# A change to a kernel

A Trainium2 kernel in raw Bass for eight cores. Each change is traced through the code before it is run; then its result is given, and at the end why.

## The inputs

From the reference program:

~~~python
D_MODEL = 1024
BATCH = 4
SEQ = 8192
DEPTH = 1
N_META = 16
GLA_HEADS = 4
GLA_DK = D_MODEL // 2
GLA_DV = D_MODEL
GLA_DKH = GLA_DK // GLA_HEADS
GLA_DVH = GLA_DV // GLA_HEADS
GLA_RANK = 16
GATE_TAU = 16.0
CHUNK = 64
META_PAD = CHUNK - N_META
CONF_CH = D_MODEL
CONF_K = 31
D_FF = 2816
FFN_K = 3
IN_WIDTHS = (GLA_DK, GLA_DK, GLA_DV, GLA_DV, GLA_RANK, 2 * CONF_CH, D_MODEL, D_MODEL)
N_IN = sum(IN_WIDTHS)
RMS_EPS = 1e-6
LN_EPS = 1e-5
def setup_inputs(seed: int = 0) -> dict:
    key = jax.random.key(seed)
    ks = jax.random.split(key, 24)
    nrm = lambda k, shape, s: jax.random.normal(k, shape, jnp.float32) * s
    return {
        "x": nrm(ks[0], (BATCH, SEQ, D_MODEL), 1.0),
        "meta_tokens": nrm(ks[1], (N_META, D_MODEL), 1.0),
        "norm_mix_g": 1.0 + nrm(ks[2], (DEPTH, D_MODEL), 0.02),
        "w_in": nrm(ks[3], (DEPTH, D_MODEL, N_IN), D_MODEL ** -0.5),
        "w_alpha_up": nrm(ks[4], (DEPTH, GLA_RANK, GLA_DK), GLA_RANK ** -0.5),
        "b_alpha": nrm(ks[5], (DEPTH, GLA_DK), 0.1),
        "gla_norm_g": 1.0 + nrm(ks[6], (DEPTH, GLA_DV), 0.02),
        "w_gla_o": nrm(ks[7], (DEPTH, GLA_DV, D_MODEL), GLA_DV ** -0.5),
        "conf_dw_w": nrm(ks[8], (DEPTH, CONF_K, CONF_CH), CONF_K ** -0.5),
        "conf_dw_b": nrm(ks[9], (DEPTH, CONF_CH), 0.02),
        "conf_ln_g": 1.0 + nrm(ks[10], (DEPTH, CONF_CH), 0.02),
        "conf_ln_b": nrm(ks[11], (DEPTH, CONF_CH), 0.02),
        "w_conf_o": nrm(ks[12], (DEPTH, CONF_CH, D_MODEL), CONF_CH ** -0.5),
        "w_out": nrm(ks[13], (DEPTH, D_MODEL, D_MODEL), D_MODEL ** -0.5),
        "norm_ffn_g": 1.0 + nrm(ks[14], (DEPTH, D_MODEL), 0.02),
        "w_up": nrm(ks[15], (DEPTH, D_MODEL, 2 * D_FF), D_MODEL ** -0.5),
        "ffn_dw_w": nrm(ks[16], (DEPTH, FFN_K, D_FF), FFN_K ** -0.5),
        "ffn_dw_b": nrm(ks[17], (DEPTH, D_FF), 0.02),
        "w_down": nrm(ks[18], (DEPTH, D_FF, D_MODEL), D_FF ** -0.5),
        "final_norm_g": 1.0 + nrm(ks[19], (D_MODEL,), 0.02),
    }
~~~

## The kernel

This version passes the check below. Parts that the changes do not touch are left out, as marked.

~~~python
import numpy as np
from contextlib import ExitStack
import concourse.bass as bass
import concourse.mybir as mybir
from concourse.bass_utils import run_bass_kernel_spmd
F32 = mybir.dt.float32
BF16 = mybir.dt.bfloat16
AF = mybir.ActivationFunctionType
ALU = mybir.AluOpType
D = 1024
NB = 3
TTM = NB * 128
# ... lines 13 to 17 left out
NR = 3 * NFQ
MR = NR // 2
# ... lines 20 to 23 left out
NPSUM = 8
PB = 4
PT = PB * 128
R_FG, R_G1, R_GG, R_CB, R_LG, R_LB, R_G2, R_CW, R_BA, R_FF = 0, 1, 2, 3, 4, 5, 6, 7, 38, 39
NROW = 64
# ... lines 29 to 32 left out
class Banks:
# ... lines 34 to 38 left out
    def take(self, *name, hold=False):
        while self.nxt in self.held:
            self.nxt = (self.nxt + 1) % NPSUM
        b = self.nxt
        self.nxt = (b + 1) % NPSUM
        if hold:
            self.held.add(b)
        u = Bank(b, self.count[b])
        self.count[b] += 1
        self.at[name] = u
        return u
    def free(self, u):
        self.held.discard(u.b)
def build_program(npre_blocks, nfull_blocks):
    nc = bass.Bass("TRN2", target_bir_lowering=False)
    dt = lambda name, shape, dtype, kind: nc.dram_tensor(name, shape, dtype, kind=kind).ap()
    xp = dt("xp", [max(npre_blocks, 1) * 128, D], F32, "ExternalInput")
# ... lines 56 to 71 left out
    ti_d = dt("conv_ti", [MR + 2, 256], F32, "ExternalInput")
    tw_d = dt("conv_tw", [NROW, NR], F32, "ExternalInput")
    identf_d = dt("identf", [128, 128], F32, "ExternalInput")
    mask_d = dt("cmask", [128, 128], F32, "ExternalInput")
# ... lines 76 to 124 left out
    assert npre_blocks % PB == 0 and nfull_blocks % NB == 0
    NPT = npre_blocks // PB
# ... lines 127 to 133 left out
    with ExitStack() as stack:
        sb = lambda name, shape, dtype: stack.enter_context(nc.sbuf_tensor(name, shape, dtype))
        sem = lambda name: stack.enter_context(nc.semaphore(name))
# ... lines 137 to 141 left out
        colv = sb("colv", [128, 8, NROW], F32)
# ... lines 143 to 148 left out
        Ti = sb("Ti", [MR + 2, 2, 128], BF16)
        WT = sb("WT", [MR, 2, D], F32)
# ... lines 151 to 155 left out
        with ExitStack() as pre:
            psbuf = lambda name, shape, dtype: pre.enter_context(nc.sbuf_tensor(name, shape, dtype))
            px = [psbuf(f"px{i}", [128, PB, D], F32) for i in range(2)]
            pxn = [psbuf(f"pxn{i}", [128, PB, D], BF16) for i in range(4)]
            pF = psbuf("pF", [128, 8, PT], BF16)
# ... lines 161 to 163 left out
            pkt = psbuf("pkt", [128, 4, PT], BF16)
            pkT = psbuf("pkT", [128, PB, 512], BF16)
            pae = psbuf("pae", [128, 4, PT], F32)
            pcum = psbuf("pcum", [128, 4, PT], F32)
            palr = psbuf("palr", [16, PT], BF16)
            pone = psbuf("pone", [128, PT], F32)
            pnb = psbuf("pnb", [128, 2, 4], F32)
            identf = psbuf("identf_s", [128, 128], F32)
            maskt = psbuf("maskt", [128, 128], F32)
            Tw = psbuf("Tw", [NROW, NR], F32)
# ... lines 174 to 176 left out
        Mb = pxn[NPT % 4]
# ... lines 178 to 188 left out
        Yb = [sb(f"Yb{i}", [MR + 2, 2, D], BF16) for i in range(2)]
# ... lines 190 to 206 left out
        psb = [stack.enter_context(nc.psum_tensor(f"ps{i}", [128, 512], F32)) for i in range(NPSUM)]
        filled = [sem(f"filled{i}") for i in range(NPSUM)]
        drained = [sem(f"drained{i}") for i in range(NPSUM)]
        piece_in = [sem(f"piece_in{i}") for i in range(NSLOT)]
        half_read = sem("half_read")
        cast_done = [sem(f"cast_done{i}") for i in range(ncast)]
        wau_in = sem("wau_in")
        cst_in = sem("cst_in")
        mask_in = sem("mask_in")
        fg_in = sem("fg_in")
        rows_zero = sem("rows_zero")
        identb_done = sem("identb_done")
        misc_done = sem("misc_done")
        mask4_done = sem("mask4_done")
        ones_done = sem("ones_done")
# ... lines 222 to 227 stand in the diff
        pscan_done = sem("pscan_done")
        pnb_done = sem("pnb_done")
        pw_done = sem("pw_done")
        Sbf0_done = sem("Sbf0_done")
        negb_done = sem("negb_done")
        trow_in = sem("trow_in")
        tab_in = sem("tab_in")
        blo_done = sem("blo_done")
        bias_kept = sem("bias_kept")
        bias_in = sem("bias_in")
        c0_done = sem("c0_done")
        x_in = [sem(f"x_in{i}") for i in range(2)]
        y_out = [sem(f"y_out{i}") for i in range(2)]
        x_sw = [sem(f"x_sw{i}") for i in range(2)]
# ... lines 242 to 273 left out
        U = P.at
# ... lines 275 to 282 left out
            return kt[:, m - 20, :]
        def cv(c, r_):
            return colv[:, c, r_:r_ + 1]
        def ffv(m, v_):
            s_, c = divmod(m, 8)
            return cv(c, R_FF + v_ * 3 + s_)
        vecs = hb[1]
        vrows = [(r_, 1, D, vin[nm][:, :]) for r_, nm in
                 [(R_G1, "norm_mix_g"), (R_GG, "gla_norm_g"), (R_CB, "conf_dw_b"), (R_LG, "conf_ln_g"),
                  (R_LB, "conf_ln_b"), (R_G2, "norm_ffn_g")]]
        vrows.append((R_CW, CK, D, cdw[:, :]))
        vrows.append((R_BA, 1, 512, vin["b_alpha"][:, :]))
        for v_ in range(4):
            src = fdw[v_:v_ + 1, :] if v_ < 3 else vin["ffn_dw_b"][:, :]
# ... lines 297 to 303 stand in the diff
        def empty(*name):
            u = U[name]
            return drained[u.b], u.n + 1
        def S_new(blk, h):
            return (S_done, 2 * blk + h // 2 + 1) if h % 2 == 0 else empty('dS', blk, h // 2)
        def prefix_over():
            return full('S', 3)
        def tensor_program(pe):
            seq = {'i': 0}
            def piece(name):
                i = seq['i']
                assert order[i] == pid[name], (name, i)
                seq['i'] = i + 1
                _, k, j = pieces[pid[name]]
                pe.wait_ge(piece_in[i % NSLOT], 16 * (i // NSLOT + 1))
                return wsl[i % NSLOT][:, 0:k * j].rearrange("p (k j) -> p k j", k=k)
            def take(*name, hold=False):
                u = P.take(*name, hold=hold)
                if u.n:
                    pe.wait_ge(drained[u.b], u.n)
                return u
            def wait_drained(*name):
                u = U[name]
                pe.wait_ge(drained[u.b], u.n + 1)
            def ws_matmul(u, wp, jc, src, TT):
                for k in range(8):
                    ins = pe.matmul(psb[u.b][:, 0:TT], wp[:, k, jc * 128:(jc + 1) * 128], src[:, k, 0:TT],
                                    start=(k == 0), stop=(k == 7))
                ins.then_inc(filled[u.b], 1)
            def ws_piece_done(u):
                piece_free.append((filled[u.b], u.n + 1))
            halves = {'n': 0}
            def as_group(tag, g, names, srcf, nb, nks):
                us = [take(*tag, b, hold=True) for b in range(nb)]
                kbase = 0
                for pi, nm in enumerate(names):
# ... lines 340 to 342 left out
                    for b in range(nb):
                        for kk in range(nk):
                            kc = kbase + kk
                            src = srcf(kc, b)
                            ins = pe.matmul(psb[us[b].b][:, 0:512], src[:, b * 128:(b + 1) * 128], wp[:, kk, :],
                                            start=(kc == 0), stop=(last and kk == nk - 1))
                        if last:
                            ins.then_inc(filled[us[b].b], 1)
                    if last:
                        piece_free.append((filled[us[-1].b], us[-1].n + 1))
# ... lines 353 to 359 left out
            def transposes(tag, g, nb, ready, rows=xn):
                pe.wait_ge(*ready)
                for cp in range(4):
                    u = take(tag, g, cp)
# ... lines 364 to 368 left out
                    ins.then_inc(filled[u.b], 1)
            def alpha_proj(g, TT):
                wp = piece('alr')
                u = take('alr', g)
# ... lines 373 to 377 left out
                ins.then_inc(filled[u.b], 1)
                ws_piece_done(u)
                wait_drained('alr', g)
                for h in range(4):
                    u = take('z', g, h)
                    pe.matmul(psb[u.b][:, 0:TT], wau[:, h * 128:(h + 1) * 128], alr_sb[:, 0:TT],
                              start=True, stop=True).then_inc(filled[u.b], 1)
            def k_proj(g, TT):
                for i in range(2):
                    wp = piece(('k', i))
                    for jc in range(2):
                        u = take('k', g, 2 * i + jc)
# ... lines 390 to 394 left out
            def kT_block(g, b):
                blk = NB * g + b
                u = take('kT', blk)
# ... lines 398 to 400 left out
                        wait_drained('k', g, h)
                for h in range(4):
                    ins = pe.transpose(pst[:, h * 128:(h + 1) * 128], kt[:, h, b * 128:(b + 1) * 128], identb[:, :])
                ins.then_inc(filled[u.b], 1)
            def state_block(g, b):
                blk = NB * g + b
                for hp in range(2):
                    u = take('dS', blk, hp)
                    if hp == 0:
                        wait_drained('kT', blk)
                        wait_drained('v', g, 0, b)
                        wait_drained('v', g, 1, b)
                    for hh in range(2):
                        h = 2 * hp + hh
# ... lines 415 to 431 stand in the diff
                else:
                    for h in range(4):
                        for n_ in range(2):
                            wait_drained('pM', NPT - 1, h, n_)
                for cp in range(4):
                    u = take('ptr', i, cp)
                    pst = psb[u.b][:, :].bitcast(BF16)
                    for c in (2 * cp, 2 * cp + 1):
                        for b in range(PB):
                            o_ = (c % 2) * PT + b * 128
                            ins = pe.transpose(pst[:, o_:o_ + 128], pxn[i % 4][:, b, c * 128:(c + 1) * 128], identb[:, :])
                    ins.then_inc(filled[u.b], 1)
            def p_alr(i):
                u = take('palr', i)
# ... lines 446 to 451 left out
                ins.then_inc(filled[u.b], 1)
            def p_z(i):
# ... lines 454 to 456 left out
                for h in range(4):
                    u = take('pz', i, h)
                    pe.matmul(psb[u.b][:, :], wau[:, h * 128:(h + 1) * 128], palr[:, :],
                              start=True, stop=True).then_inc(filled[u.b], 1)
            def p_k(i):
                for h in range(4):
                    u = take('pk', i, h)
# ... lines 464 to 466 left out
                    ins.then_inc(filled[u.b], 1)
            def p_kT(i):
                for h in range(4):
                    wait_drained('pk', i, h)
                for b in range(PB):
                    u = take('pkT', i, b)
# ... lines 473 to 475 left out
                    ins.then_inc(filled[u.b], 1)
            def p_M(i, half):
                if half == 0:
                    for b in range(PB):
                        wait_drained('pkT', i, b)
                for h in (2 * half, 2 * half + 1):
                    for n_ in range(2):
                        u = take('pM', i, h, n_)
                        for b in range(PB):
                            ins = pe.matmul(psb[u.b][:, :], pkT[:, b, h * 128:(h + 1) * 128],
                                            pxn[i % 4][:, b, n_ * 512:(n_ + 1) * 512], start=(b == 0), stop=(b == PB - 1))
                        ins.then_inc(filled[u.b], 1)
            def p_state():
                for gg in range(2):
                    us = [take('S', 2 * gg + hh, hold=True) for hh in range(2)]
                    if gg == 0:
                        for cp in range(4):
                            wait_drained('ptr', NPT, cp)
                    for kh in range(2):
                        wp = piece(('v', gg, kh))
                        for hh in range(2):
                            h = 2 * gg + hh
                            for kk in range(4):
                                kc = 4 * kh + kk
                                ins = pe.matmul(psb[us[hh].b][:, 0:256], pF[:, kc, h * 128:(h + 1) * 128],
                                                wp[:, kk, hh * 256:(hh + 1) * 256], start=(kc == 0), stop=(kc == 7))
                            if kh == 1:
                                ins.then_inc(filled[us[hh].b], 1)
                        if kh == 0:
                            ins.then_inc(half_read, 1)
                            halves['n'] += 1
                            piece_free.append((half_read, halves['n']))
                        else:
                            piece_free.append((filled[us[1].b], us[1].n + 1))
                    for u in us:
                        P.free(u)
            p_transposes(0)
# ... lines 513 to 519 stand in the diff
                    p_transposes(i + 1)
                    p_alr(i + 1)
                p_kT(i)
                p_M(i, 0)
            p_M(NPT - 1, 1)
            def head_transposes(ti):
                transposes('tru', ti, NB, (xn_done, 2 * NB * ti + NB))
            for ti in range(NFULL):
                g = ti
                TT = TTM
                if ti == 0:
                    head_transposes(0)
                    p_transposes(NPT)
                    p_state()
                    alpha_proj(0, TT)
                k_proj(g, TT)
                for i in range(2):
                    wp = piece(('q', i))
                    for jc in range(2):
                        u = take('q', g, 2 * i + jc)
# ... lines 540 to 546 left out
                def gates(nm, pieces_of):
                    for i in pieces_of:
                        wp = piece((nm, i))
                        for jc in range(2):
                            u = take(nm, g, 2 * i + jc)
                            ws_matmul(u, wp, jc, Fm[0], TT)
                        ws_piece_done(u)
                def gla_scores(b):
                    sl = slice(b * 128, (b + 1) * 128)
                    u = take('sc', g, b)
# ... lines 557 to 563 left out
                    ins.then_inc(filled[u.b], 1)
                def gla_out(b):
                    sl = slice(b * 128, (b + 1) * 128)
                    blk = NB * g + b
                    us = [take('o', blk, 0, hold=True), take('o', blk, 1, hold=True)]
# ... lines 569 to 572 left out
                    for h in range(4):
# ... lines 574 to 578 left out
                        if h % 2 == 1:
                            ins.then_inc(filled[u.b], 1)
# ... lines 581 to 583 left out
                def conv_to(b):
# ... lines 585 to 588 left out
                    for m in range(2):
                        for n_ in range(2):
                            u = take('cf', blk, m, n_)
# ... lines 592 to 594 left out
                            rows = slice(m * MR, (m + 1) * MR)
                            pe.matmul(psb[u.b][0:MR, :], Td[:, 0, rows], cb[:, blk % 4, cols], start=True, stop=False)
                            pe.matmul(psb[u.b][0:MR, :], Td[:, 1, rows], cb[:, (blk + 3) % 4, cols], start=False,
                                      stop=True).then_inc(filled[u.b], 1)
                def conv_from(b):
# ... lines 600 to 602 left out
                    for n_ in range(2):
                        u = take('cy', blk, n_)
# ... lines 605 to 608 left out
                        pe.matmul(psb[u.b][:, :], Ti[0:MR, 1, :], Yb[blk % 2][0:MR, 1, cols], start=False,
                                  stop=True).then_inc(filled[u.b], 1)
# ... lines 611 to 636 left out
                transposes('ctr', g, NB, (drained[u.b], u.n + 1), xc)
                for i in range(4):
                    wp = piece(('go', i))
                    for jc in range(2):
                        u = take('go', g, 2 * i + jc)
# ... lines 642 to 646 left out
                for i in range(4):
                    wp = piece(('co', i))
                    for jc in range(2):
                        u = take('co', g, 2 * i + jc)
# ... lines 651 to 662 left out
                for i in range(11):
# ... lines 664 to 668 left out
                    for jc in range(2):
                        u = take('ua', g, 2 * i + jc, hold=True)
# ... lines 671 to 674 left out
                    for jc in range(2):
                        u = take('ub', g, 2 * i + jc)
# ... lines 677 to 690 left out
        def scalar_program(act):
# ... lines 692 to 709 left out
            def evict_transposes(tag, g, nb, grow, dst):
                n_ = nb * 128
                for cp in (0, 2):
                    u = U[tag, g, cp]
                    pst = psb[u.b][:, :].bitcast(BF16)
                    act.activation(out=dst[:, 2 * cp, 0:n_], in_=pst[:, 0:n_], func=AF.Copy,
                                   scale=cv(2 * cp, grow))._wait_ge(*full(tag, g, cp))
                    act.activation(out=dst[:, 2 * cp + 1, 0:n_], in_=pst[:, TTM:TTM + n_], func=AF.Copy,
                                   scale=cv(2 * cp + 1, grow)).then_inc(drained[u.b], 1)
            def alpha(g, TT, nb, every):
                u = U['alr', g]
                act.activation(out=alr_sb[:, 0:TT], in_=psb[u.b][0:16, 0:TT],
                               func=AF.Copy)._wait_ge(*full('alr', g)).then_inc(drained[u.b], 1)
                for h in range(4):
# ... lines 724 to 726 left out
                    act.activation(out=a_e[:, h % 3, 0:TT], in_=psb[u.b][:, 0:TT], func=AF.Exp, scale=-1.0,
                                   bias=negb[:, h:h + 1])._wait_ge(*full('z', g, h)).then_inc(drained[u.b], 1)
# ... lines 729 to 731 left out
                        act.activation(out=ebt[:, h, 0:TT], in_=a_B[:, h % 2, 0:TT], func=AF.Exp,
                                       scale=-1.0 / 16)._wait_ge(scan_done, 4 * g + h + 1).then_inc(eb_done, 1)
                    else:
                        for b in range(nb):
                            c_ = b * 128 + 127
                            ins = act.activation(out=ebt[:, h, c_:c_ + 1], in_=a_B[:, h % 2, c_:c_ + 1],
                                                 func=AF.Exp, scale=-1.0 / 16)
                            if b == 0:
                                ins._wait_ge(scan_done, 4 * g + h + 1)
                        ins.then_inc(eb_done, 1)
                    act.activation(out=enbt[:, h, 0:TT], in_=a_B[:, h % 2, 0:TT], func=AF.Exp,
                                   scale=1.0 / 16).then_inc(enb_done, 1)
            def kT_evict(g, b):
                blk = NB * g + b
# ... lines 746 to 760 stand in the diff
                    n['ss'] += 1
            def p_rstd(i):
                if i >= 2:
                    act.wait_ge(pxn_done, PB * (i - 1))
                rstd_chain(PB, D, RMS_EPS, 4 * (i % 2))
            def p_softplus(i):
                for h in range(4):
                    u = U['pz', i, h]
                    if i:
                        act.wait_ge(*empty('pk', i - 1, h))
                    act.activation(out=pae[:, h, :], in_=psb[u.b][:, :], func=AF.Exp, scale=-1.0,
                                   bias=negb[:, h:h + 1])._wait_ge(*full('pz', i, h)).then_inc(drained[u.b], 1)
                    act.activation(out=pae[:, h, :], in_=pae[:, h, :], func=AF.Ln,
                                   bias=1.0)._wait_ge(*empty('pz', i, h)).then_inc(psp_ln, 1)
# ... lines 775 to 778 left out
            def p_evict_transposes(i):
                for cp in (0, 2):
                    u = U['ptr', i, cp]
                    pst = psb[u.b][:, :].bitcast(BF16)
                    act.activation(out=pF[:, 2 * cp, :], in_=pst[:, 0:PT], func=AF.Copy,
                                   scale=cv(2 * cp, R_G1))._wait_ge(*full('ptr', i, cp))
                    act.activation(out=pF[:, 2 * cp + 1, :], in_=pst[:, PT:2 * PT], func=AF.Copy,
                                   scale=cv(2 * cp + 1, R_G1)).then_inc(drained[u.b], 1)
            def p_evict_alr(i):
                u = U['palr', i]
                act.activation(out=palr[:, :], in_=psb[u.b][0:16, :],
                               func=AF.Copy)._wait_ge(*full('palr', i)).then_inc(drained[u.b], 1)
            def p_evict_kT(i):
                for b in range(PB):
                    u = U['pkT', i, b]
                    act.activation(out=pkT[:, b, :], in_=psb[u.b][:, :].bitcast(BF16)[:, 0:512],
                                   func=AF.Copy)._wait_ge(*full('pkT', i, b)).then_inc(drained[u.b], 1)
            def head_norm(ti):
                g = ti
                H = hb[g % 2]
                def ready(b):
                    if b == 0 and ti:
                        act.wait_ge(*full('tru2', g - 1, 3))
                    return (x_in[g % 2], 16) if g < 2 else (x_sw[g % 2], 16 * (g // 2))
                squares(H, lambda b: xn[:, b, :], NB, ready)
                rstd_chain(NB, D, RMS_EPS)
                scale_rows(H, NB)
            for i in range(2):
# ... lines 807 to 812 stand in the diff
                p_softplus(i)
                p_weights(i)
                if i + 2 < NPT:
                    p_squares(i + 2, (0, 1))
                if i + 1 < NPT:
                    p_evict_transposes(i + 1)
                    p_evict_alr(i + 1)
                p_evict_kT(i)
                if i + 2 < NPT:
                    p_squares(i + 2, (2, 3))
                    p_rstd(i + 2)
            head_norm(0)
            evict_transposes('tru', 0, NB, R_G1, Fm[0])
            p_evict_transposes(NPT)
            for h in range(4):
                u = U['S', h]
                act.activation(out=Sbf[:, h, :], in_=psb[u.b][:, 0:256],
                               func=AF.Copy)._wait_ge(*full('S', h)).then_inc(Sbf0_done, 1)
            for ti in range(NFULL):
# ... lines 832 to 836 left out
                for gg in range(2):
                    for b in range(NB):
                        u = U['v', g, gg, b]
                        act.activation(out=vt[:, b, gg * 512:(gg + 1) * 512], in_=psb[u.b][:, 0:512],
                                       func=AF.Copy)._wait_ge(*full('v', g, gg, b)).then_inc(drained[u.b], 1)
                def r_evict(gg):
                    for b in range(NB):
                        u = U['r', g, gg, b]
                        act.activation(out=rs[:, b, gg * 512:(gg + 1) * 512], in_=psb[u.b][:, 0:512],
                                       func=AF.Silu)._wait_ge(*full('r', g, gg, b)).then_inc(drained[u.b], 1)
                def c2_evict(gg):
                    for b in range(NB):
                        u = U['c2', g, gg, b]
                        act.activation(out=sigc[:, gg, b, :], in_=psb[u.b][:, 0:512],
                                       func=AF.Sigmoid)._wait_ge(*full('c2', g, gg, b)).then_inc(drained[u.b], 1)
                def gla_norm(b):
                    blk = NB * g + b
                    for h in range(4):
                        if h % 2 == 0:
                            act.wait_ge(*full('o', blk, h // 2))
# ... lines 857 to 878 left out
                def gate_evict(nm, sg, cs):
                    for c in cs:
                        u = U[nm, g, c]
                        act.activation(out=sg[:, c, 0:TT], in_=psb[u.b][:, 0:TT],
                                       func=AF.Sigmoid)._wait_ge(*full(nm, g, c)).then_inc(drained[u.b], 1)
# ... lines 884 to 906 left out
                for cp in range(4):
                    u = U['ctr', g, cp]
                    pst = psb[u.b][:, :].bitcast(BF16)
                    for cc in range(2):
# ... lines 911 to 913 left out
                        if cc == 0:
                            ins._wait_ge(*full('ctr', g, cp))
                        else:
                            ins.then_inc(drained[u.b], 1)
# ... lines 918 to 934 left out
                def ff_tap2(m):
                    if NFC * ti + m >= 3:
                        act.wait_ge(silu_done, NFC * ti + m - 2)
                    act.activation(out=a_e[:, m % 3, 0:TT], in_=psb[U['ua', g, m].b][:, 2:2 + TT], func=AF.Identity,
                                   scale=ffv(m, 2), bias=ffv(m, 3))._wait_ge(*full('ua', g, m)).then_inc(tap2_done, 1)
# ... lines 940 to 950 left out
                    act.wait_ge(u2_tail, ti + 1)
                if ti + 1 < NFULL:
                    evict_transposes('tru', g + 1, NB, R_G1, Fm[0])
                    alpha(g + 1, TT, NB, True)
                squares(H, lambda b: rs[:, b, :], NB, lambda b: empty('dn', g, 1, b))
                rstd_chain(NB, D, RMS_EPS)
        def vector_program(dve):
            n = {'rstd': 0}
            dve.memset(vecs[0:NROW, 0, :], 0.0).then_inc(rows_zero, 1)
            dve.memset(pone[:, :], 1.0)
            dve.memset(pnb[:, :, :], 0.0)
            dve.memset(elast[:, :], 1.0)
            dve.memset(Fh[:, :, 0:2], 0.0).then_inc(zeros_done, 1)
            for c in range(8):
# ... lines 965 to 975 stand in the diff
            dve.wait_ge(zeros_done, 1)
            def evict_transposes(tag, g, nb, grow, dst):
                n_ = nb * 128
                for cp in (1, 3):
                    u = U[tag, g, cp]
                    pst = psb[u.b][:, :].bitcast(BF16)
                    dve.tensor_scalar(dst[:, 2 * cp, 0:n_], pst[:, 0:n_], cv(2 * cp, grow), None,
                                      ALU.mult)._wait_ge(*full(tag, g, cp))
                    dve.tensor_scalar(dst[:, 2 * cp + 1, 0:n_], pst[:, TTM:TTM + n_], cv(2 * cp + 1, grow), None,
                                      ALU.mult).then_inc(drained[u.b], 1)
            def scans(g, TT):
                for h in range(4):
                    if 4 * g + h >= 2:
                        dve.wait_ge(enb_done, 4 * g + h - 1)
                    dve.tensor_tensor_scan(a_B[:, h % 2, 0:TT], rmask[:, 0:TT], a_e[:, h % 3, 0:TT], 0.0,
                                           ALU.mult, ALU.add)._wait_ge(sp_ln, 4 * g + h + 1).then_inc(scan_done, 1)
            def k_evict(g, TT):
                for h in range(4):
                    u = U['k', g, h]
                    dve.wait_ge(enb_done, 4 * g + h + 1)
                    dve.tensor_tensor(kt[:, h, 0:TT], psb[u.b][:, 0:TT], enbt[:, h, 0:TT],
                                      ALU.mult)._wait_ge(*full('k', g, h)).then_inc(drained[u.b], 1)
            def state_block(g, b):
                blk = NB * g + b
                for hp in range(2):
                    u = U['dS', blk, hp]
                    for hh in range(2):
# ... lines 1003 to 1008 left out
                        if hh == 0:
                            ins._wait_ge(*full('dS', blk, hp)).then_inc(S_done, 1)
                        else:
                            ins.then_inc(drained[u.b], 1)
            def p_scans(i):
# ... lines 1014 to 1020 left out
                dve.scalar_tensor_tensor(pnb[:, i % 2, :], pcum[:, :, PT - 1], -1.0 / 16, pnb[:, (i + 1) % 2, :],
                                         ALU.mult, ALU.add)._wait_ge(pscan_done, 4 * i + 4).then_inc(pnb_done, 1)
            def p_gather(i, half):
                for h in (2 * half, 2 * half + 1):
                    for n_ in range(2):
# ... lines 1026 to 1031 left out
                        else:
                            to = M32 if i < NPT - 1 else Mb
                            ins = dve.tensor_tensor(to[:, h, cols], psb[u.b][:, :], M32[:, h, cols], ALU.add)
                        ins._wait_ge(*full('pM', i, h, n_)).then_inc(drained[u.b], 1)
            def p_decayed_k(i):
                for h in range(4):
                    u = U['pk', i, h]
                    dve.wait_ge(pw_done, 4 * i + h + 1)
                    dve.tensor_tensor(pkt[:, h, :], psb[u.b][:, :], pae[:, h, :],
                                      ALU.mult)._wait_ge(*full('pk', i, h)).then_inc(drained[u.b], 1)
            def p_evict_transposes(i):
                for cp in (1, 3):
                    u = U['ptr', i, cp]
                    pst = psb[u.b][:, :].bitcast(BF16)
                    dve.tensor_scalar(pF[:, 2 * cp, :], pst[:, 0:PT], cv(2 * cp, R_G1), None,
                                      ALU.mult)._wait_ge(*full('ptr', i, cp))
                    dve.tensor_scalar(pF[:, 2 * cp + 1, :], pst[:, PT:2 * PT], cv(2 * cp + 1, R_G1), None,
                                      ALU.mult).then_inc(drained[u.b], 1)
            p_evict_transposes(0)
            dve.wait_ge(mask_in, 16)
            for h in range(4):
                dve.tensor_copy(mask4[:, h * 128:(h + 1) * 128], maskt[:, :]).then_inc(mask4_done, 1)
            for i in range(NPT):
# ... lines 1055 to 1060 stand in the diff
                p_gather(i, 0)
            p_gather(NPT - 1, 1)
            evict_transposes('tru', 0, NB, R_G1, Fm[0])
            p_evict_transposes(NPT)
            for h in range(4):
                u = U['S', h]
                dve.wait_ge(Sbf0_done, h + 1)
                dve.tensor_copy(S32[:, h, :], psb[u.b][:, 0:256]).then_inc(drained[u.b], 1)
            dve.memset(cb[:, 3, :], 0.0).then_inc(c0_done, 1)
            dve.memset(rmask[:, :], 1.0).then_inc(misc_done, 1)
            dve.wait_ge(misc_done, 1)
            for b in range(NB):
                dve.memset(rmask[:, b * 128:b * 128 + 1], 0.0).then_inc(misc_done, 1)
            dve.wait_ge(misc_done, 1 + NB)
            for ti in range(NFULL):
# ... lines 1076 to 1078 left out
                base = NPT + 1 + ti * 3
# ... lines 1080 to 1082 left out
                for h in range(4):
                    u = U['q', g, h]
                    dve.wait_ge(eb_done, 4 * g + h + 1)
                    dve.scalar_tensor_tensor(qt[:, h, 0:TT], psb[u.b][:, 0:TT], 128.0 ** -0.5, ebt[:, h, 0:TT],
                                             ALU.mult, ALU.mult)._wait_ge(*full('q', g, h)).then_inc(drained[u.b], 1)
                def masked(b):
                    u = U['sc', g, b]
                    dve.tensor_tensor(sTs[:, b, :], psb[u.b][:, 0:512], mask4[:, :],
                                      ALU.mult)._wait_ge(*full('sc', g, b)).then_inc(drained[u.b], 1)
# ... lines 1092 to 1097 left out
                def gla_gate(b):
                    blk = NB * g + b
                    for hp in range(2):
# ... lines 1101 to 1103 left out
                        dve.tensor_tensor(orr[:, b, cols], psb[u.b][:, :], rs[:, b, cols], ALU.mult)._wait_ge(
                            gsq_done, 4 * blk + 2 * hp + 2).then_inc(drained[u.b], 1)
                def gated(gg):
                    for b in range(NB):
                        u = U['c1', g, gg, b]
                        dve.wait_ge(*empty('c2', g, gg, b))
                        dve.tensor_tensor(cb[:, (NB * g + b) % 4, gg * 512:(gg + 1) * 512], psb[u.b][:, 0:512],
                                          sigc[:, gg, b, :], ALU.mult)._wait_ge(*full('c1', g, gg, b)).then_inc(
                                              drained[u.b], 1)
                def product(b):
                    blk = NB * g + b
                    if blk >= 2:
                        dve.wait_ge(*full('cy', blk - 2, 1))
                    elif b == 0:
                        dve.wait_ge(bias_in, 32)
                    for m in range(2):
                        for n_ in range(2):
                            u = U['cf', blk, m, n_]
                            cols = slice(n_ * 512, (n_ + 1) * 512)
                            dve.tensor_tensor(Yb[blk % 2][0:MR, m, cols], psb[u.b][0:MR, :], WT[:, m, cols],
                                              ALU.mult)._wait_ge(*full('cf', blk, m, n_)).then_inc(drained[u.b], 1)
                def moments(b):
                    blk = NB * g + b
                    for n_ in range(2):
                        dve.bn_stats(bns[:, b, n_, :], psb[U['cy', blk, n_].b][:, :])._wait_ge(
                            *full('cy', blk, n_)).then_inc(bns_done, 1)
                    dve.bn_aggr(mv[:, b, :], bns[:, b, :, :].rearrange("p a c -> p (a c)"))._wait_ge(
                        bns_done, 2 * blk + 2).then_inc(mv_done, 1)
                def normed(b):
                    blk = NB * g + b
                    for n_ in range(2):
                        u = U['cy', blk, n_]
                        dve.tensor_scalar(xc[:, b, n_ * 512:(n_ + 1) * 512], psb[u.b][:, :], mv[:, b, 0:1],
                                          lnr[:, b:b + 1], ALU.subtract, ALU.mult)._wait_ge(
                                              lnr_done, blk + 1).then_inc(drained[u.b], 1)
# ... lines 1139 to 1156 left out
                for m in range(8):
                    u = U['go', g, m]
                    dve.tensor_tensor(sg1[:, m, 0:TT], psb[u.b][:, 0:TT], sg1[:, m, 0:TT],
                                      ALU.mult)._wait_ge(*full('go', g, m)).then_inc(drained[u.b], 1)
                for m in range(8):
# ... lines 1162 to 1164 left out
                    dve.tensor_tensor(mtmp[:, m % 2, 0:TT], psb[u.b][:, 0:TT], sg2[:, m, 0:TT],
                                      ALU.mult)._wait_ge(*full('co', g, m)).then_inc(drained[u.b], 1)
                for gg in range(2):
                    for b in range(NB):
                        u = U['wo', g, gg, b]
                        dve.tensor_tensor(H[:, b, gg * 512:(gg + 1) * 512], psb[u.b][:, 0:512],
                                          H[:, b, gg * 512:(gg + 1) * 512],
                                          ALU.add)._wait_ge(*full('wo', g, gg, b)).then_inc(drained[u.b], 1)
# ... lines 1173 to 1177 left out
                def ff_taps(m):
# ... lines 1179 to 1183 left out
                    dve.scalar_tensor_tensor(A_, psb[ua.b][:, 0:TT], ffv(m, 0), A_, ALU.mult,
                                             ALU.add)._wait_ge(ff_done, n_ + 1).then_inc(drained[ua.b], 1)
                def ff_gate(m):
                    ub = U['ub', g, m]
                    dve.wait_ge(*full('ub', g, m))
                    dve.tensor_tensor(actT(m)[:, 0:TT], psb[ub.b][:, 0:TT], a_B[:, m % 2, 0:TT],
                                      ALU.mult)._wait_ge(silu_done, NFC * ti + m + 1).then_inc(drained[ub.b], 1)
# ... lines 1191 to 1198 left out
                for gg in range(2):
                    for b in range(NB):
                        u = U['dn', g, gg, b]
                        dve.tensor_tensor(H[:, b, gg * 512:(gg + 1) * 512], psb[u.b][:, 0:512],
                                          H[:, b, gg * 512:(gg + 1) * 512],
                                          ALU.add)._wait_ge(*full('dn', g, gg, b)).then_inc(drained[u.b], 1)
# ... lines 1205 to 1212 left out
        def gpsimd_program(pool):
            pool.dma_start(out=wau[:, :], in_=w_au[:, :]).then_inc(wau_in, 16)
            pool.dma_start(out=Td[:, :, :], in_=tf_d.rearrange("p (a r) -> p a r", a=2)).then_inc(tab_in, 16)
            pool.dma_start(out=Ti[:, :, :], in_=ti_d.rearrange("p (a r) -> p a r", a=2)).then_inc(tab_in, 16)
            def cast(gi):
                for p_i, (src, k, j) in enumerate(pieces):
                    if cast_group[p_i] == gi:
                        pool.dma_start(out=wsc[p_i][:, 0:k * j].rearrange("p (k j) -> p k j", k=k),
                                       in_=src).then_inc(cast_done[gi], 16)
            def p_scale(i):
                for b in range(PB):
                    c_ = 4 * (i % 2) + b
                    ins = pool.tensor_scalar(pxn[i % 4][:, b, :], px[i % 2][:, b, :], st_r[:, c_:c_ + 1], 0.0, ALU.mult,
                                             ALU.add)
                    if b == 0:
# ... lines 1228 to 1235 stand in the diff
            p_scale(1)
            for i in range(NPT):
                if i + 2 < NPT:
                    p_scale(i + 2)
                cast(i + 3)
            for gi in range(NPT + 3, ncast):
                cast(gi)
            pool.wait_ge(*prefix_over())
            for ti in range(NFULL):
                g = ti
                TT = TTM
                pool.wait_ge(grstd_done, ti + 1)
                for h in range(4):
                    ins = pool.tensor_scalar(xn[:, 2, h * 256:(h + 1) * 256], orr[:, 2, h * 256:(h + 1) * 256],
# ... lines 1250 to 1256 left out
                pool.tensor_scalar(xn[:, 2, :], hb[g % 2][:, 2, :], st_r[:, 2:3], 0.0, ALU.mult, ALU.add)._wait_ge(
                    rstd_done, NPT + 1 + ti * 3 + 1).then_inc(xn_done, 1)
                pool.tensor_copy(Fh[:, :, 0:2], Fh[:, :, TT:TT + 2])._wait_ge(
                    *full('ua', g, NFC - 1)).then_inc(u2_tail, 1)
# ... lines 1261 to 1267 left out
        def sync_program(sp):
            st = {'i': 0}
            def stream(upto):
                while st['i'] < min(upto, len(order)):
                    i = st['i']
                    p = order[i]
                    n_ = pieces[p][1] * pieces[p][2]
                    if i < 5 + NP:
                        sp.wait_ge(cast_done[cast_group[p]], cast_total[cast_group[p]])
                    if i >= NSLOT:
                        s_, v_ = piece_free[i - NSLOT]
                        sp.wait_ge(s_, v_)
                    sp.dma_start(out=wsl[i % NSLOT][:, 0:n_], in_=wsc[p][:, 0:n_]).then_inc(piece_in[i % NSLOT], 16)
                    st['i'] = i + 1
            def load(g):
                sp.dma_start(out=hb[g % 2][:, :, :],
                             in_=xf[g * TTM:(g + 1) * TTM, :].rearrange("(b p) d -> p b d", p=128)).then_inc(x_in[g % 2], 16)
            def p_load(i):
                r_ = (NPT - 1 - i) * PT
                if i >= 2:
# ... lines 1288 to 1302 stand in the diff
            sp.wait_ge(cast_done[0], cast_total[0])
            sp.dma_start(out=pwa[:, :, :], in_=wsc[0][:, 0:128].rearrange("p (k j) -> p k j", k=8)).then_inc(pw_in, 16)
            for i in range(2):
                sp.dma_start(out=pwk[:, i, :, :],
                             in_=wsc[1 + i].rearrange("p (k j) -> p k j", k=8)).then_inc(pw_in, 16)
            sp.dma_start(out=fgb[:, :], in_=vin["final_norm_g"].partition_broadcast(128)).then_inc(fg_in, 16)
            for i in range(2, NPT):
                p_load(i)
            load(0)
            u = U['wt', 1, 1]
            sp.wait_ge(filled[u.b], u.n + 1)
            load(1)
            stream(4)
            sp.wait_ge(*prefix_over())
            sp.wait_ge(bias_kept, 32)
            for i in range(2):
                sp.dma_start(out=Yb[i][MR:MR + 2, 0, :], in_=cbias[:, :]).then_inc(bias_in, 16)
            stream(len(order))
            sp.wait_ge(y_out[0], 16 * ((NFULL + 1) // 2))
            sp.wait_ge(y_out[1], 16 * (NFULL // 2))
# ... lines 1323 to 1342 left out
def conv_tables():
# ... lines 1344 to 1352 left out
    inv = np.concatenate([gr + gi, gi, -gr], axis=0).reshape(2, MR, 128)
    ti = np.zeros((MR + 2, 2, 128))
    ti[:MR] = inv.transpose(1, 0, 2)
    ti[MR:, 0] = 1.0
    p, q = np.cos(np.outer(HALO - np.arange(CK), th)), -np.sin(np.outer(HALO - np.arange(CK), th))
    tw = np.zeros((NROW, NR))
    tw[R_CW:R_CW + CK] = np.concatenate([p, q - p, p + q], axis=1)
    as_f32 = lambda a, n: np.ascontiguousarray(a.reshape(n, -1).astype(np.float32))
    return {"conv_tf": as_f32(tf, 128), "conv_ti": as_f32(ti, MR + 2), "conv_tw": as_f32(tw, NROW)}
def make_core_inputs(inputs, npre, nfull, cores=None):
    x = np.asarray(inputs["x"], dtype=np.float32)
    B, S, _ = x.shape
    meta = np.asarray(inputs["meta_tokens"], dtype=np.float32)
    sq = lambda k: np.ascontiguousarray(np.asarray(inputs[k], dtype=np.float32)[0])
    common = {
# ... lines 1368 to 1370 left out
        "identf": np.eye(128, dtype=np.float32),
# ... lines 1372 to 1379 left out
    for b in range(B):
# ... lines 1381 to 1383 left out
        ma["xp"] = np.zeros((max(npre, 1) * 128, D), np.float32)
# ... lines 1385 to 1387 left out
        mb["xp"] = np.ascontiguousarray(seq[0:max(npre, 1) * 128])
# ... lines 1389 to 1393 left out
    B, S, _ = x.shape
# ... lines 1395 to 1407 left out
~~~

## The check

Each version is built for the chip and then run in the instruction-level simulator with its race detector on. The run must end, and the outputs must be finite and agree with the reference within bounds. A version can fail by a data race, a semaphore race, a deadlock, NaN or inf, wrong values, a read of memory that it has not written, or a refusal by the build. The simulator fills memory that was never written with NaN and refuses most reads of bytes that still belong to an earlier tile.

## Change 1, to the kernel above

~~~diff
--- before.py
+++ after.py
@@ -222,6 +222,8 @@
         zeros_done = sem("zeros_done")
         pw_in = sem("pw_in")
         px_in = [sem(f"px_in{i}") for i in range(2)]
+        p0_in = [sem(f"p0_in{i}") for i in range(PB)]
+        id_in = sem("id_in")
         pxn_done = sem("pxn_done")
         psp_exp = sem("psp_exp")
         psp_ln = sem("psp_ln")
@@ -297,7 +299,7 @@
             for s_ in range(3):
                 n_ = 1024 if s_ < 2 else DFF - 2048
                 vrows.append((R_FF + v_ * 3 + s_, 1, n_, src[:, s_ * 1024:s_ * 1024 + n_]))
-        CST = 16 * (2 + len(vrows))
+        CST = 16 * (1 + len(vrows))
         def full(*name):
             u = U[name]
             return filled[u.b], u.n + 1
@@ -415,17 +417,19 @@
                         ins = pe.matmul(psb[u.b][:, hh * 256:(hh + 1) * 256], kTs[:, b, h * 128:(h + 1) * 128],
                                         vt[:, b, h * 256:(h + 1) * 256], start=True, stop=True)
                     ins.then_inc(filled[u.b], 1)
+            pe.wait_ge(identb_done, 1)
             pe.wait_ge(cst_in, CST)
             for c in range(8):
                 u = take('vec', c)
                 pe.transpose(psb[u.b][:, 0:NROW], vecs[0:NROW, 0, c * 128:(c + 1) * 128],
                              identf[0:NROW, 0:NROW]).then_inc(filled[u.b], 1)
-            for m in range(2):
-                for n_ in range(2):
-                    u = take('wt', m, n_)
-                    pe.matmul(psb[u.b][0:MR, :], Tw[:, m * MR:(m + 1) * MR], vecs[0:NROW, 0, n_ * 512:(n_ + 1) * 512],
-                              start=True, stop=True).then_inc(filled[u.b], 1)
-            pe.wait_ge(identb_done, 1)
+            def conv_weights():
+                for m in range(2):
+                    for n_ in range(2):
+                        u = take('wt', m, n_)
+                        pe.matmul(psb[u.b][0:MR, :], Tw[:, m * MR:(m + 1) * MR],
+                                  vecs[0:NROW, 0, n_ * 512:(n_ + 1) * 512],
+                                  start=True, stop=True).then_inc(filled[u.b], 1)
             def p_transposes(i):
                 if i < NPT:
                     pe.wait_ge(pxn_done, PB * (i + 1))
@@ -513,7 +517,9 @@
             p_alr(0)
             for i in range(NPT):
                 p_z(i)
-                if i:
+                if i == 0:
+                    conv_weights()
+                else:
                     p_M(i - 1, 1)
                 p_k(i)
                 if i + 1 < NPT:
@@ -746,15 +752,21 @@
                 u = U['kT', blk]
                 act.activation(out=kTs[:, b, :], in_=psb[u.b][:, :].bitcast(BF16)[:, 0:512],
                                func=AF.Copy)._wait_ge(*full('kT', blk)).then_inc(drained[u.b], 1)
-            act.wait_ge(cst_in, CST)
+            act.wait_ge(rows_zero, 1)
+            for r_, nr, n_, src in vrows:
+                act.dma_start(out=vecs[r_:r_ + nr, 0, 0:n_], in_=src).then_inc(cst_in, 16)
+            act.dma_start(out=Tw[:, :], in_=tw_d[:, :]).then_inc(cst_in, 16)
+            act.wait_ge(id_in, 16)
             act.activation(out=identb[:, :], in_=identf[:, :], func=AF.Copy).then_inc(identb_done, 1)
-            act.wait_ge(negb_done, 1)
             def p_squares(i, bs):
                 for b in bs:
                     if b == 0:
                         if i >= 4:
                             act.wait_ge(*full('pM', i - 4, 3, 1))
-                        act.wait_ge(px_in[i % 2], 16 * (i // 2 + 1))
+                        if i:
+                            act.wait_ge(px_in[i % 2], 16 * (i // 2 + i % 2))
+                    if i == 0:
+                        act.wait_ge(p0_in[b], 16)
                     c_ = 4 * (i % 2) + b
                     act.activation(out=pxn[i % 4][:, b, :], in_=px[i % 2][:, b, :], func=AF.Square,
                                    accum_out=st_ss[:, c_:c_ + 1]).then_inc(ss_done, 1)
@@ -807,6 +819,7 @@
                 p_squares(i, range(PB))
                 p_rstd(i)
             act.wait_ge(bias_kept, 32)
+            act.wait_ge(negb_done, 1)
             p_evict_transposes(0)
             p_evict_alr(0)
             for i in range(NPT):
@@ -965,11 +978,6 @@
                 u = U['vec', c]
                 dve.tensor_copy(colv[:, c, :], psb[u.b][:, 0:NROW])._wait_ge(*full('vec', c)).then_inc(drained[u.b], 1)
                 dve.wait_ge(drained[u.b], u.n + 1)
-            for m in range(2):
-                for n_ in range(2):
-                    u = U['wt', m, n_]
-                    dve.tensor_copy(WT[:, m, n_ * 512:(n_ + 1) * 512],
-                                    psb[u.b][0:MR, :])._wait_ge(*full('wt', m, n_)).then_inc(drained[u.b], 1)
             dve.tensor_copy(bhi, brow)._wait_ge(trow_in, 16).then_inc(blo_done, 1)
             dve.tensor_tensor(blo, brow, bhi, ALU.subtract)._wait_ge(blo_done, 1).then_inc(blo_done, 1)
             dve.tensor_scalar(negb[:, :], colv[:, 0:4, R_BA], -1.0, None, ALU.mult).then_inc(negb_done, 1)
@@ -1055,6 +1063,12 @@
                 p_scans(i)
                 if i:
                     p_gather(i - 1, 1)
+                else:
+                    for m in range(2):
+                        for n_ in range(2):
+                            u = U['wt', m, n_]
+                            dve.tensor_copy(WT[:, m, n_ * 512:(n_ + 1) * 512],
+                                            psb[u.b][0:MR, :])._wait_ge(*full('wt', m, n_)).then_inc(drained[u.b], 1)
                 p_decayed_k(i)
                 if i + 1 < NPT:
                     p_evict_transposes(i + 1)
@@ -1228,8 +1242,7 @@
                         ins._wait_ge(rstd_done, i + 1)
                     ins.then_inc(pxn_done, 1)
             cast(0)
-            pool.wait_ge(identb_done, 1)
-            pool.wait_ge(negb_done, 1)
+            pool.wait_ge(px_in[1], 16)
             cast(1)
             p_scale(0)
             cast(2)
@@ -1288,15 +1301,14 @@
                     sp.wait_ge(pxn_done, PB * (i - 1))
                 sp.dma_start(out=px[i % 2][:, :, :],
                              in_=xp[r_:r_ + PT, :].rearrange("(b p) d -> p b d", p=128)).then_inc(px_in[i % 2], 16)
-            p_load(0)
-            sp.dma_start(out=identf[:, :], in_=identf_d[:, :]).then_inc(cst_in, 16)
-            sp.wait_ge(rows_zero, 1)
-            for r_, nr, n_, src in vrows:
-                sp.dma_start(out=vecs[r_:r_ + nr, 0, 0:n_], in_=src).then_inc(cst_in, 16)
-            sp.dma_start(out=maskt[:, :], in_=mask_d[:, :]).then_inc(mask_in, 16)
-            sp.dma_start(out=Tw[:, :], in_=tw_d[:, :]).then_inc(cst_in, 16)
+            for b in range(PB):
+                r_ = (NPT - 1) * PT + b * 128
+                sp.dma_start(out=px[0][:, b, :], in_=xp[r_:r_ + 128, :]).then_inc(p0_in[b], 16)
+                if b == 0:
+                    sp.dma_start(out=identf[:, :], in_=identf_d[:, :]).then_inc(id_in, 16)
             sp.dma_start(out=brow, in_=vin["conf_dw_b"][:, :]).then_inc(trow_in, 16)
             p_load(1)
+            sp.dma_start(out=maskt[:, :], in_=mask_d[:, :]).then_inc(mask_in, 16)
             sp.wait_ge(blo_done, 2)
             sp.dma_start(out=cbias[0:1, :], in_=bhi).then_inc(bias_kept, 16)
             sp.dma_start(out=cbias[1:2, :], in_=blo).then_inc(bias_kept, 16)
~~~

### Trace

1. The diff, hunk by hunk.
 - Semaphores: four `p0_in` and one `id_in` are added.
 - `CST` goes from 16*(2+len(vrows)) to 16*(1+len(vrows)).
 - PE: the `identb_done` wait moves before the `vec` transposes. The four `wt` matmuls (`Tw`, `vecs`) become `conv_weights()`.
 - PE loop: `conv_weights()` runs at i == 0, between `p_z(0)` and `p_k(0)`.
 - ACT start: the `vecs` rows and `Tw` are loaded on its queue after `rows_zero`, and `id_in` replaces `cst_in`. The early `negb_done` wait goes, and `p_squares` waits on `p0_in` and a new `px_in` count.
 - ACT: `negb_done` is waited after `bias_kept`.
 - DVE: the four `WT` copies move from startup to after `p_scans(0)`.
 - Pool: the waits on `identb_done` and `negb_done` become `px_in[1]` ≥ 16.
 - SP: `px[0]` arrives in four blocks, `identf` goes to `id_in`, the row loads leave, and `maskt` follows `p_load(1)`.

2. Is `CST` exact? The old increments were `identf`, `Tw` and len(vrows) rows. Now `identf` uses `id_in`, and ACT issues len(vrows) rows plus `Tw`, all on `cst_in`. The sum is 16*(1+len(vrows)), the full total, so PE passes only when every one has landed. The Trainium skill's DMA page says only the full count means all data landed; the total meets that.

3. Who writes `vecs` before the row loads? DVE does `dve.memset(vecs[0:NROW, 0, :], 0.0).then_inc(rows_zero, 1)`, and ACT waits `rows_zero` ≥ 1 before its first `act.dma_start`. Rows are disjoint: 0 to 6, 7 to 37, 38, 39 onward. `Tw` is written once. A DMA from ACT is an HWDGE copy without cast or transpose, F32 to F32, hence legal.

4. `identf`: PE reads it in the `vec` transposes, but `cst_in` no longer covers it. The chain is DMA, `id_in` 16, ACT wait, `identb` activation, `identb_done`, then `pe.wait_ge(identb_done, 1)`. That wait stands ahead of the transposes, so the order is transitive.

5. `px[0]` blocks: row r_ = (NPT-1)*PT + b*128 goes to `px[0][:, b, :]`. The old pattern "(b p) d -> p b d" put row b*128+p in the same place. For i = 0, ACT waits `p0_in[b]` ≥ 16 before the square of each b. Pool's `p_scale(0)` waits `rstd_done` ≥ 1, which follows all four squares, so it too is behind all four loads.

6. `px_in` counts: load 0 no longer increments `px_in[0]`.
 - i = 1 waits `px_in[1]` for 16*(0+1) = 16, from load 1.
 - i = 2 waits `px_in[0]` for 16*(1+0) = 16, its first increment.
 - i = 3 waits 16*(1+1) = 32, the second on `px_in[1]`; i = 4 waits 32; i = 7 waits 64.

 `p_load(2)` waits `pxn_done` ≥ 4, after `p_scale(0)`, hence after the last read of load 0. Can Pool's wait for 16 on `px_in[1]` be met by load 3? Load 3 waits `pxn_done` ≥ 8, which Pool gives only later; the wait belongs to load 1 alone.

7. PSUM banks. `vec` takes 0 to 7. Then `ptr` 0 takes 0 to 3, `palr` 4, `pz` 5, 6, 7, 0, `wt` 1, 2, 3, 4, `pk` 5, 6, 7, 0, and `ptr` 1 takes 1 to 4. No bank is held here. `wt` needs `ptr` cp 1 and 3 (drained by DVE), cp 2 (ACT) and `palr` (ACT). `pk` needs the four `pz` drains from `p_softplus(0)`. `ptr` 1 needs the four `wt` drains. After `wt`, the rotation has made as many takes as before, so later banks are unchanged. Each reader waits `full` on its own use number, and `take` waits `drained[u.b], u.n`.

8. Does the new order close a cycle? DVE runs `p_evict_transposes(0)`, the mask copies, `p_scans(0)`, `WT`, `p_decayed_k(0)`, and the eviction of `ptr` 1. `p_scans(0)` needs ACT's softplus, which needs `pz`, filled before `wt`. `WT` needs `wt` filled, which rests only on step 7's drains, all earlier on DVE and ACT. `p_decayed_k(0)` needs `pk` and `pw_done`; ACT gives the latter in `p_weights(0)`, before it waits for `ptr` 1. ACT waits for `ptr` 1 later, and that needs the `WT` drains, which depend on nothing after `p_softplus(0)` on ACT as far as printed. No cycle.

9. Start-up cycle? SP issues the `px[0]` blocks, `identf`, `brow`, `px[1]` and `maskt` with no wait among them, and only then waits `blo_done` ≥ 2. DVE reaches `blo` after the eight `colv` copies, which need PE after `identb_done` and `cst_in`; both come from ACT before its squares. ACT's `bias_kept` wait needs SP's `cbias` stores, after `blo_done`. Pool's new wait is only for load 1. SP's `cast_done[0]` is given by `cast(0)`, issued before Pool's new wait. Every chain ends.

10. The early `negb_done` wait: what did it guard on ACT? `colv` scales are first read in `p_evict_transposes(0)`, and `negb` in `p_softplus(0)`. Both follow the moved wait. DVE waits on each `colv` drain and then writes `negb`, so `negb_done` covers both. Before that wait ACT now runs `p_squares` and `p_rstd` for i = 0, 1, touching `px`, `pxn`, `st_ss` and whatever `rstd_chain` reads. `rstd_chain` is left out; none of the printed startup memsets (`vecs`, `pone`, `pnb`, `elast`, `Fh`) has the look of an operand for it.

11. `brow`, `bhi`, `blo`: their placement is left out. SP's old `rows_zero` wait preceded `brow`; that memset covers only `vecs[0:NROW, 0, :]`, so the loss matters only if `brow` lay in those bytes, which also receive the rows. If `brow` lay in `pxn[0]` or `pxn[1]`, the early squares would meet it; nothing printed says so. The `cbias` stores read `bhi` and `blo`, and ACT still waits `bias_kept` before the evictions, as it did after the same squares.

12. `load(1)` overwrites `hb[1]`, which is `vecs`. It waits `filled` for `('wt', 1, 1)`, bank 4, use 2, hence value 3 (`vec`, `palr`, `wt`). That is PE's last read of `vecs`, and PE matmuls complete in program order per the Trainium skill's tensor page. Does the later `wt` stall SP for ever? No: `stream(4)` follows it, but prefix weights `pwa` and `pwk` are loaded earlier, and the PE prefix up to `wt` takes no `piece`.

13. `Tw` is a prefix buffer, and its last read now comes at i = 0. Any later tile over it would sit behind `prefix_over()`, filled `('S', 3)`, later on PE. `WT` is read in `product`, behind `cf`; PE waited on `wt` drains in `ptr` 1, so DVE's read follows its write through PE's semaphore.

14. Pool lost `identb_done` and `negb_done`. Its first operations after them are casting DMAs into `wsc` and `p_scale(0)`, which reads `px[0]` and `st_r` and writes `pxn[0]` after `rstd_done`. Neither reads `identb` or `negb`.

15. `maskt` still raises `mask_in` by 16, and DVE waits on it before the copies. Five more semaphores are taken; the total cannot be formed from the printed lines.

16. No printed fault remains. The riskiest new access is `conv_weights()` reading `vecs` long after startup, beside `load(1)`; `sp.wait_ge(filled[u.b], u.n + 1)` closes it. The residue is the unseen placement of `brow` and the body of `rstd_chain`. The forecast is a pass.

Verdict before the run: it passes the check (chance of passing: 82 in 100).

### Result

The version passed the check. It also gave the right result on a Trainium2 chip.

## Why change 1 passed

A near version failed with a data race:

~~~text
RaceCondition: Single-core race (core 0)
READ(identf_s) without proper synchronization with prior op WRITE(identf_s) that updates id_in to 16, but this READ only waited on id_in >= 0. The prior op is SDMA packets on HWDGE queue of SP (qSPDynamicHW) engines 0,1,2,3,4,5,6,7,8,9,10,11,12,13,14,15 (#1 on engine 0).
Prior Instruction I-25656 :  SP DMACopy out=[dt.float32@identf_s_set:[[128, 128], [1, 128]]] in=[dt.float32@identf_set:[[128, 128], [1, 128]]] queue=qSPDynamicHW mode=Copy oob_is_err=True cce_op=AluOpType.bypass single_packet=False ant_dge_precooked=True  update:S[id_in]+=16
[cut]
~~~

From that version to this one:

~~~diff
--- before.py
+++ after.py
@@ -418,4 +418,5 @@
                                         vt[:, b, h * 256:(h + 1) * 256], start=True, stop=True)
                     ins.then_inc(filled[u.b], 1)
+            pe.wait_ge(identb_done, 1)
             pe.wait_ge(cst_in, CST)
             for c in range(8):
@@ -423,5 +424,4 @@
                 pe.transpose(psb[u.b][:, 0:NROW], vecs[0:NROW, 0, c * 128:(c + 1) * 128],
                              identf[0:NROW, 0:NROW]).then_inc(filled[u.b], 1)
-            pe.wait_ge(identb_done, 1)
             def conv_weights():
                 for m in range(2):
~~~

The easiest place to break was `identf`. In the kernel before the change its load counted on `cst_in`, so `pe.wait_ge(cst_in, CST)` covered both operands of the `vec` transposes. The change moves that load to `id_in`, and only ACT waits on `id_in`. PE is kept right by `pe.wait_ge(identb_done, 1)`, now ahead of the transposes. ACT waits `id_in` ≥ 16, then its activation reads `identf` and increments `identb_done`, so PE's read of `identf[0:NROW, 0:NROW]` follows the landed DMA through two semaphores.

The near version held the same wait after the `vec` loop. There PE passed `cst_in` alone, which counts the rows and `Tw` but no longer `identf`. The message names exactly this: a READ of `identf_s` unordered with the SP DMACopy that updates `id_in` to 16, the reader having waited only on `id_in >= 0`. The reading instruction is cut off; it is one of the PE `vec` transposes, since moving that wait is the only difference between the two versions and only those eight transposes lie between its two places.

The rule comes from the Trainium skill's DMA page (data has landed only at the full count), and the detector's message shows it enforced here: a reader ordered behind that count, directly or through another engine, is safe, and this one was not.

The trace in hindsight. The forecast was right. Step 4 decided it, following `identf` through `id_in` and `identb_done` to PE. Recounted: `CST` is len(vrows) rows plus `Tw`; `px_in` gives 16, 16, 32, 32 for i = 1 to 4; `('wt', 1, 1)` is bank 4's third use, value 3; five semaphores are added.

One detail is false and harmless: step 3 gives the first rows as 0 to 6, but the printed `vrows` starts at `R_G1` = 1, so rows 1 to 6 are loaded and row 0 keeps the zeros of the memset; the rows are disjoint all the same. Steps 10 and 11 rested on left-out lines: the body of `rstd_chain` and the placement of `brow`, `bhi` and `blo`. Step 8 rested partly on the unprinted `p_weights`, and step 13 on the unprinted placement of any later tiles over `Tw`. The pass settles these for the simulator, and the chip run gave right results too. Step 16 ranked `conv_weights()` reading `vecs` as the riskiest access, while the near version failed on `identf`, which step 4 had closed.

To carry over. When a load is moved from a shared semaphore to its own, list every engine that reads that buffer and check that each is still ordered behind the new count before its first read, directly or through another engine's increment.
